# A change to a kernel

A Trainium2 kernel in raw Bass. Each change is traced through the code before it is run; then its result is given, and at the end why.

## The inputs

From the reference program:

~~~python
D_MODEL = 1024
BATCH = 1
SEQ = 1024
DEPTH = 2
MIX_WIDTH = D_MODEL
A_WIDTH = MIX_WIDTH // 2
B_WIDTH = MIX_WIDTH - A_WIDTH
A_HEADS = 4
A_V_HEAD = A_WIDTH // A_HEADS
A_QK_HEAD = A_V_HEAD // 2
B_HEAD = 64
B_Q_HEADS = B_WIDTH // B_HEAD
B_KV_HEADS = 2
B_REP = B_Q_HEADS // B_KV_HEADS
GRID_W = 64
ROPE_THETA = 10000.0
NUM_BUCKETS = 32
MAX_DISTANCE = 128
Q_BLOCK = 128
EPS = 1e-6
SPLIT_SIZES = [A_WIDTH, A_WIDTH, A_WIDTH, A_WIDTH,
               B_WIDTH, B_KV_HEADS * B_HEAD, B_KV_HEADS * B_HEAD, B_WIDTH]
IN_COLS = sum(SPLIT_SIZES)
SPLIT_POINTS = [int(v) for v in np.cumsum(SPLIT_SIZES)[:-1]]
D_MIX = D_MODEL
A_WIDTH_2 = D_MIX // 2
A_GROUPS = 8
A_GDIM = A_WIDTH_2 // A_GROUPS
CHUNK = 128
B_HEADS = 8
HEAD_DIM = (D_MIX - A_WIDTH_2) // B_HEADS
B_WIDTH_2 = B_HEADS * HEAD_DIM
IDX_HEADS = 8
IDX_DIM = HEAD_DIM
TOPK_MAX = 256
LN_EPS = 1e-5
ALPHA = (2.0 * DEPTH) ** 0.25
BETA = (8.0 * DEPTH) ** -0.25
D_IN = sum(SPLITS)
_drawn_inputs = setup_inputs
def setup_inputs(seed=0):
    out = dict(first_inputs(seed))
    for name, value in second_inputs(seed + 1).items():
        if name != "x":
            out[name + "_2"] = value
    return out
def setup_inputs(seed=0):
    import zlib
    import numpy as np
    out = dict(_drawn_inputs(seed))
    spreads = {}
    factors = {'q_norm_g': 8.0,
     'k_norm_g': 8.0,
     'v_norm_g_2': 31.692,
     'v_norm_b_2': 29.407,
     'b_spatial_2': 8.0}
    for name, (base, spread) in spreads.items():
        noise = np.random.default_rng([zlib.crc32(name.encode()), seed]).standard_normal(out[name].shape)
        drawn = base * np.exp(spread * noise) if base else spread * noise
        out[name] = __import__('jax').numpy.asarray(drawn.astype(out[name].dtype))
    for name, factor in factors.items():
        out[name] = (out[name] * factor).astype(out[name].dtype)
    return out
~~~

## The kernel

This version passes the check below. Parts that the changes do not touch are left out, as marked.

~~~python
import math
from contextlib import ExitStack
import numpy as np
import concourse.bass as bass
from concourse import mybir
ALU = mybir.AluOpType
ACT = mybir.ActivationFunctionType
F32 = mybir.dt.float32
F32R = mybir.dt.float32r
I32 = mybir.dt.int32
BF16 = mybir.dt.bfloat16
I16 = mybir.dt.int16
U16 = mybir.dt.uint16
AX = mybir.AxisListType.X
P = 128
BANK = 512
D = 1024
S = 1024
# ... lines 19 to 21 left out
DEPTH = 2
HD = 64
A_HEADS = 4
B_HEADS = 8
# ... lines 26 to 31 left out
ALPHA = (2.0 * DEPTH) ** 0.25
MASKED = -1e30
EARLY = 2
_named = {}
def unique(name):
    _named[name] = _named.get(name, 0) + 1
# ... lines 38 to 47 stand in the diff
        self.sems.append(s)
        return s
    def sems_of(self, name, n):
        return [self.sem(f"{name}{i}") for i in range(n)]
# ... lines 52 to 66 stand in the diff
        def _(sp):
            for s in Phase.stale:
                sp.sem_clear(s)
    for s in Phase.stale:
        nc.release_semaphore(s)
    Phase.stale = []
class Steps:
    def __init__(self, eng, sem):
        self.eng, self.sem, self.n = eng, sem, 0
    def __call__(self, ins):
        self.n += 1
        ins.then_inc(self.sem, 1)
        self.eng.wait_ge(self.sem, self.n)
# ... lines 80 to 99 left out
def layer_constants():
    init = [0.8 - 0.6 * math.exp(-0.3 * l) for l in range(DEPTH)]
# ... lines 102 to 106 left out
def build(nc, a, out):
    with ExitStack() as ctx:
        def sb(name, shape, dt=F32, c=ctx):
            return c.enter_context(nc.sbuf_tensor(unique(name), shape, dt))
        ps = ctx.enter_context(nc.psum_tensor("ps", [P, 8, BANK], F32))
# ... lines 112 to 114 left out
        env = dict(ps=ps, ident=ident, ones_mean=ones_mean, nhalf=nhalf, sb=sb,
                   xcur=nc.dram_tensor("xcur", [S, D], F32, kind="Internal").ap(),
                   bias_rows=nc.dram_tensor("bias_rows", [A_HEADS, 2 * S], F32, kind="Internal"),
                   bias_tiles=nc.dram_tensor("bias_tiles", [A_HEADS * P, 2 * S - P], F32, kind="Internal").ap(),
                   gates=nc.dram_tensor("gates", [2, 8, P, BANK], F32, kind="Internal").ap(),
# ... lines 120 to 129 left out
        hh, hl = both_halves(nc, hs)
        early = early_chunks(nc, a, hs, "w_in", 0, 2048)
        opening_phase(nc, a, env, a["x"], env["g_cols"][:, 0, :], hh, hl, early)
        for l in range(DEPTH):
            hs, hh, hl, early = first_layer(nc, a, env, l, hs, hh, hl, early, a["x"] if l == 0 else env["xcur"],
                                            env["xcur"])
        first.close()
        for l in range(DEPTH):
            hs, hh, hl, early = second_layer(nc, a, env, l, hs, hh, hl, early, out if l == DEPTH - 1 else env["xcur"])
        hs.close()
        clear_stale(nc)
def opening_phase(nc, a, env, x_from, gain_cols, hh, hl, early):
# ... lines 142 to 149 left out
    with ExitStack() as c:
        def sb(name, shape, dt=F32):
            return c.enter_context(nc.sbuf_tensor(unique(name), shape, dt))
# ... lines 153 to 175 left out
        with Phase(nc) as ph:
            (zeroed, made, cond_in, lam_loaded, pos_in, bias_in, kept_in, mult, copied, stored, bent, dotted, exped,
             reduced, waved, own) = [ph.sem(n) for n in (
# ... lines 179 to 181 left out
            (sums, var_ready, rstd_ready, rows_ready, turned, gained, lo_done) = [ph.sem(n) for n in (
                "sums", "var_ready", "rstd_ready", "rows_ready", "turned", "gained", "lo_done")]
            @ph.sync
            def _(sp):
                for t in range(T):
                    sp.dma_start(xt[:, t, :], x_from[t * P:(t + 1) * P, :]).then_inc(x_in[t], 16)
# ... lines 188 to 195 left out
                for e, name in enumerate(("q_norm_g", "k_norm_g")):
                    sp.dma_start(env["qk_gain"][:, :, e, :], a[name].unsqueeze(0).broadcast_to([P, DEPTH, HD])).then_inc(
                        kept_in, 16)
                for ch, (tile, sem) in enumerate(early.slots):
                    sp.dma_start(tile, early.weights(ch)).then_inc(sem, 16)
# ... lines 201 to 219 left out
            def _(act):
# ... lines 221 to 229 left out
                act.dma_start(lam_in[:, :, :, :].rearrange("p l a d -> p l (a d)"),
                              a["diff_lambda"].rearrange("l a d -> l (a d)").unsqueeze(0).broadcast_to(
                                  [P, DEPTH, 4 * HD])).then_inc(lam_loaded, 16)
                act.dma_start(consts[:, :, :],
                              a["layer_constants"].unsqueeze(0).broadcast_to([P, DEPTH, 2])).then_inc(lam_loaded, 16)
# ... lines 235 to 273 left out
            def _(dve):
# ... lines 275 to 284 left out
                def split(u):
# ... lines 286 to 288 left out
                    nc.vector.scalar_tensor_tensor(hl[:, k, dst], ps[:, u % 4, :], gain_cols[:, k:k + 1],
                                                   hh[:, k, dst].bitcast(F32), ALU.mult, ALU.subtract).then_inc(lo_done, 1)
# ... lines 291 to 305 left out
                pairs = lam_in[:, :, :, :].rearrange("p l (c two) d -> p (l c) two d", two=2)
# ... lines 307 to 325 left out
class Early:
    def __init__(self, nc, tile, weights):
        self.weights, self.tile = weights, tile
        self.slots = [(tile[:, i, :], nc.alloc_semaphore(unique("early_in"))) for i in range(EARLY)]
# ... lines 330 to 336 left out
def first_project_phase(nc, a, env, l, hh, hl, bq, bkv, aq, ak, av, cos_sin, qk_gain, early):
    ps = env["ps"]
    R = 4
    BQ, BKV, GATE_A, GATE_B, AV, AQ, AK = range(7)
# ... lines 341 to 344 left out
    gates = (GATE_A, GATE_B)
# ... lines 346 to 354 left out
    with ExitStack() as c:
        def sb(name, shape, dt=F32):
            return c.enter_context(nc.sbuf_tensor(unique(name), shape, dt))
# ... lines 358 to 379 left out
        with Phase(nc) as ph:
            w_in, ada_in = ph.sems_of("w_in", R), ph.sems_of("ada_in", 2)
            (hi_done, lo_done, bank_done, act_emptied, dve_emptied, tanh_done, gate_out, ada_used, ada_out, squared,
             summed, powed, own) = [ph.sem(n) for n in (
# ... lines 384 to 390 left out
            def _(sp):
                for ch in range(C):
# ... lines 393 to 398 left out
                    for i, gate in enumerate(gates):
                        if ch == opens(gate) + R:
                            for b in range(8):
                                sp.wait_ge(dve_emptied, dve_base[gate] + b + 1)
                                sp.dma_start(env["gates"][i, b], into[gate][:, b, :]).then_inc(gate_out, 16)
# ... lines 404 to 410 left out
            def _(act):
# ... lines 412 to 441 left out
                def square(u):
                    t, j = units[u]
                    n = items[j][1] * HD
                    sem, value = emptied_at(BQ if j == 0 else BKV, t)
                    act.wait_ge(sem, value)
# ... lines 447 to 559 left out
            def _(pe):
                for ch in range(C):
# ... lines 562 to 565 left out
                    for b in range(8):
                        if k == 0 and g >= 1:
                            sem, value = emptied_at(g - 1, b)
                            pe.wait_ge(sem, value)
# ... lines 570 to 582 left out
def heads_phase(nc, env, tag, groups, queries, group_of, y_of, bias=None, load=(), ahead=(), gating=()):
    causal = bias is not None
    ps, ident = env["ps"], env["ident"]
    QB, RING, SLOTS, NS = 4, 16, 4, 4
    NP = len(group_of)
# ... lines 588 to 601 left out
    def keys(g):
        return (query_tile(g) + 1) * P if causal else S
    def ring_at(slot):
        return sum(keys(g) for g in range(slot))
    def tiles(n):
        return QB * (half_of(n) + 1) if causal else T
    def tile_lo(n, j):
        return max(0, j - QB * half_of(n)) * P if causal else 0
    stacks = []
    for p in range(NP):
# ... lines 612 to 618 left out
    for z, (_, at) in enumerate(stacks):
# ... lines 620 to 627 left out
    rank = {e: i for i, e in enumerate([e for e in order if e[0] == "attn"])}
    moved = {e: i + 1 for i, e in enumerate([e for e in order if e[0] == "stack"])}
    last_tile = [number["attn", n, tiles(n) - 1] + 1 for n in range(NSB)]
    last_rank = [rank["attn", n, tiles(n) - 1] + 1 for n in range(NSB)]
    stack_of = {what: z for z, (what, _) in enumerate(stacks)}
    with ExitStack() as c:
        def sb(name, shape, dt=F32):
            return c.enter_context(nc.sbuf_tensor(unique(tag + name), shape, dt))
        key_st = sb("key_stack", [P, NG, 2, S], F32R)
# ... lines 637 to 642 stand in the diff
        atl = sb("attn_t_lo", [P, SLOTS, BANK], F32R)
# ... lines 644 to 651 stand in the diff
        def scale_of(z):
            return 1.0 if stacks[z][0][0] == "k" else HD ** -0.5
        def bank(e):
            return 4 + number[e] % 3
# ... lines 656 to 659 left out
                return ps[:, pair:pair + 2, 0:kn // 2]
            return ps[:, pair, 0:kn]
        def row_view(row, g):
            kn = keys(g)
# ... lines 664 to 670 stand in the diff
                 "th_done", "tl_done", "pv_done", "o_read", "o_sum", "y_done", "zeroed", "biased", "mixed")]
            y_in = ph.sem(tag + "y_in")
            @ph.sync
            def _(sp):
                for dst, src in load:
                    sp.dma_start(dst, src).then_inc(y_in, 16)
                for dst, src, sem in ahead:
                    sp.dma_start(dst, src).then_inc(sem, 16)
            @ph.block.scalar
            def _(act):
                def take(e):
# ... lines 682 to 690 left out
                    kk, lo = rank[e], tile_lo(e[1], e[2])
                    if kk >= SLOTS:
                        act.wait_ge(pv_done, kk - SLOTS + 1)
                    nc.scalar.activation(ath[:, kk % SLOTS, lo:], ps[:, bank(e), lo:], ACT.Copy).then_inc(th_done, 1)
                def close(n):
                    rows = slice((n % 2) * HD, (n % 2 + 1) * HD)
                    act.wait_ge(pv_done, last_rank[n])
                    if n >= 1:
                        act.wait_ge(o_sum, n)
                    nc.scalar.activation(o_hi[rows, :], ps[0:HD, 7, :], ACT.Copy).then_inc(o_read, 1)
                    if n >= 1:
                        act.wait_ge(y_done, n)
                    nc.scalar.activation(o_lo[rows, :], ps[HD:2 * HD, 7, :], ACT.Copy).then_inc(o_read, 1)
# ... lines 704 to 723 left out
            def _(dve):
                def take(e):
# ... lines 726 to 735 left out
                    if kk >= SLOTS:
                        dve.wait_ge(pv_done, kk - SLOTS + 1)
# ... lines 738 to 770 left out
            def _(pool):
                def close(n):
                    rows = slice((n % 2) * HD, (n % 2 + 1) * HD)
                    pool.wait_ge(o_read, 2 * n + 2)
                    pool.wait_ge(normed, min(QB * n + READ, NB))
                    nc.gpsimd.tensor_tensor(o_lo[rows, :], o_lo[rows, :], o_hi[rows, :], ALU.add).then_inc(o_sum, 1)
# ... lines 777 to 780 left out
                    nc.gpsimd.tensor_tensor(y, y, o_lo[rows, :], ALU.mult).then_inc(y_done, 1)
                    pool.wait_ge(y_done, n + 1)
                def gate(z):
# ... lines 784 to 786 left out
                    nc.gpsimd.tensor_tensor(y, y, total, ALU.mult).then_inc(mixed, 1)
# ... lines 788 to 799 left out
            def _(pe):
                def turn(e):
                    i = number[e]
                    if i >= 3:
# ... lines 804 to 806 left out
                        else:
                            pe.wait_ge(tl_done, rank[before] + 1)
# ... lines 809 to 825 left out
                def product(e):
# ... lines 827 to 829 left out
                    kk, lo = rank[e], tile_lo(n, j)
# ... lines 831 to 834 left out
                    if j == 0 and n >= 1:
                        pe.wait_ge(o_read, 2 * n)
                    nc.tensor.matmul(ps[:, 7, lo:], v, ath[:, kk % SLOTS, lo:], start=(j == 0), stop=False)
                    nc.tensor.matmul(ps[:, 7, lo:], v, atl[:, kk % SLOTS, lo:], start=False,
                                     stop=(j == tiles(n) - 1)).then_inc(pv_done, 1)
                def scores(g):
# ... lines 841 to 849 left out
                    w = BANK if not causal else kn // 2 if kn > BANK else max(kn, 2 * P)
# ... lines 851 to 858 left out
                for g in range(START, END + 1):
                    for e in plan.get(g - 2, []):
                        product(e)
                    if g % 2 and 0 <= g + 1 < NB:
# ... lines 863 to 868 stand in the diff
    NB, NSB = T * A_HEADS, 2 * A_HEADS
    START, END = -2, NB + 13
    plan = {g: [] for g in range(START, END + 1)}
    for h in range(A_HEADS):
# ... lines 873 to 878 left out
    rank = {e: i for i, e in enumerate([e for e in order if e[0] == "attn"])}
# ... lines 880 to 882 left out
    def multiplied_all(n):
        return rank["attn", n, T - 1] + 1
# ... lines 885 to 887 left out
    with ExitStack() as c:
        def sb(name, shape, dt=F32):
            return c.enter_context(nc.sbuf_tensor(unique("a_" + name), shape, dt))
# ... lines 891 to 909 left out
        with Phase(nc) as ph:
            (nat_hi, nat_lo, v_hi, v_lo, turned, scored, shifted, exped, inverted, ratio_done, scaled, combined,
             th_done, tl_done, pv_done, o_read, mean_done, sq4_done, var_done, pow_done, diag_done, spread, o_scaled,
             y_done) = [ph.sem("a_" + n) for n in (
# ... lines 914 to 942 left out
            def _(act):
                def take(e):
# ... lines 945 to 953 left out
                    if kk >= SLOTS:
                        act.wait_ge(pv_done, kk - SLOTS + 1)
                    nc.scalar.activation(ath[:, kk % SLOTS, :], ps[:, bank(e), :], ACT.Copy).then_inc(th_done, 1)
                def read_out(n):
                    act.wait_ge(pv_done, multiplied_all(n))
                    if n >= 2:
                        act.wait_ge(y_done, n - 1)
                    nc.scalar.activation(osb[:, n % 2, :], ps[:, 6, :], ACT.Copy, scale=gain).then_inc(o_read, 1)
                    if n >= 1:
                        act.wait_ge(mean_done, n)
                    nc.scalar.activation(osq[:, :], ps[:, 6, :], ACT.Square).then_inc(o_read, 1)
# ... lines 965 to 974 left out
                for g in range(START, END + 1):
# ... lines 976 to 982 left out
                    if i == 3 and 0 <= h < A_HEADS:
                        if h >= 2:
                            act.wait_ge(pv_done, multiplied_all(2 * (h - 2) + 1))
# ... lines 986 to 1058 left out
            def _(pool):
# ... lines 1060 to 1076 left out
                def gate(n):
# ... lines 1078 to 1081 left out
                    nc.gpsimd.tensor_tensor(y, osb[:, n % 2, :].rearrange("p (t c) -> p t c", c=P),
                                            gate_at(n), ALU.mult).then_inc(y_done, 1)
# ... lines 1084 to 1091 left out
            def _(pe):
                def turn(e):
                    i = number[e]
                    if i >= 2:
# ... lines 1096 to 1098 left out
                        else:
                            pe.wait_ge(tl_done, rank[before] + 1)
# ... lines 1101 to 1113 left out
                def product(e):
# ... lines 1115 to 1117 left out
                    kk, h = rank[e], n // 2
# ... lines 1119 to 1121 left out
                    if j == 0 and n >= 1:
                        pe.wait_ge(o_read, 2 * n)
# ... lines 1124 to 1127 left out
                    nc.tensor.matmul(ps[:, 6, :], v_l, p_h, start=False, stop=(j == T - 1)).then_inc(pv_done, 1)
# ... lines 1129 to 1143 left out
                def mean(n):
                    pe.wait_ge(o_read, 2 * n + 2)
# ... lines 1146 to 1155 left out
                for g in range(START, END + 3):
# ... lines 1157 to 1159 left out
                        scores(g)
                    if due(g, 12) is not None:
                        mean(due(g, 12))
                    if due(g, 14) is not None:
# ... lines 1164 to 1170 stand in the diff
    R, FIRST = 3, 3
    DVE_FULL = K // 2 if rms else 0
    raw, full, rows_of = free[0:R], free[R], free[R + 1:R + len(post)]
    O = len(opened)
    xt, yt, nt = late[0:4], late[4:6], late[6:8]
    with ExitStack() as c:
        def sb(name, shape, dt=F32):
            return c.enter_context(nc.sbuf_tensor(unique(name), shape, dt))
# ... lines 1179 to 1182 left out
        mv = sb("o_mv", [P, 2, T, 2])
        rstd = sb("o_rstd", [P, 2, T])
        nb = sb("o_shift", [P, 2, T])
        emits = {s: [] for s in range(T + 4)}
# ... lines 1187 to 1193 stand in the diff
                 "rows_in", "src_hi", "src_lo", "w_hi", "w_lo", "prod_done", "freed", "x_new", "normed", "rows_done",
                 "turned", "full_act", "full_dve", "out_hi", "out_lo", "own")]
            squared, var_done, root, shifted = [ph.sems_of(n, 2) for n in ("squared", "var_done", "root", "shifted")]
            part_in, mod_bias, mod_sum, mod_taken, gate_out = [ph.sem(n) for n in (
# ... lines 1198 to 1200 left out
            def raw_of(k):
                return opened[k][0] if k < O else raw[(k - O) % R]
            def pair(t):
                return ps[:, 2 * (t % 3):2 * (t % 3) + 2, :].rearrange("p b n -> p (b n)")
            def by_tile(chunk):
                return chunk.rearrange("p (t c) -> p t c", c=P)
            def stat(row, e, t):
# ... lines 1208 to 1213 stand in the diff
                    sp.dma_start(raw_of(k), w_out(k)).then_inc(w_in[(k - O) % R], 16)
                    if k == O + R - 1:
                        for line, src in zip(rows_of, post[1:]):
                            sp.dma_start(line, src).then_inc(rows_in, 16)
                        if mod is not None:
                            sp.dma_start(full, row(a["b_ada_2"][mod, 2 * D:])).then_inc(mod_bias, 16)
                if mod is not None:
                    sp.wait_ge(w_lo, K)
                    for i in range(R):
                        sp.dma_start(raw[i], env["ada_sums"][mod, :, i * D:(i + 1) * D]).then_inc(part_in, 16)
                sp.wait_ge(src_lo, K)
                for t in range(4):
                    sp.dma_start(xt[t], x_from[tokens(t), :]).then_inc(x_in[t], 16)
                if early is not None:
                    for ch, (tile, sem) in enumerate(early.slots):
                        sp.dma_start(tile, early.weights(ch)).then_inc(sem, 16)
                for t in range(T):
                    if t == 2 and mod is not None:
                        sp.wait_ge(mod_taken, 4)
                        sp.dma_start(env["gate_rows"][mod], raw[0]).then_inc(gate_out, 16)
                    sp.wait_ge(x_new, t + 1)
                    sp.dma_start(x_to[tokens(t), :], xt[t % 4]).then_inc(stored[t % 4], 16)
                    if t + 4 < T:
                        if following is not None:
                            sp.wait_ge(rows_done, t + 1)
                        sp.wait_ge(stored[t], 16)
                        sp.dma_start(xt[t], x_from[tokens(t + 4), :]).then_inc(x_in[t], 16)
                for t in range(4):
                    sp.wait_ge(stored[t], 32)
                if mod is not None:
                    sp.wait_ge(gate_out, 16)
            @ph.block.scalar
            def _(act):
# ... lines 1247 to 1266 left out
                def emit(t):
                    scale, shift = following[0], following[1]
                    act.wait_ge(turned, t + 1)
                    if t == 0 and mod is not None:
# ... lines 1271 to 1273 left out
                    for k in range(K - DVE_FULL):
                        ins = nc.scalar.activation(full[:, k * P:(k + 1) * P], ps[:, 6 + k // 4, k % 4 * P:(k % 4 + 1) * P],
                                                   ACT.Identity, scale=scale[:, k:k + 1],
                                                   bias=0.0 if shift is None else shift[:, k:k + 1])
                    ins.then_inc(full_act, 1)
                    act.wait_ge(full_act, t + 1)
                    if DVE_FULL:
# ... lines 1281 to 1289 stand in the diff
                    else:
                        act.wait_ge(w_in[(k - O) % R], 16 * ((k - O) // R + 1))
                    nc.scalar.activation(wh[:, k, :], raw_of(k), ACT.Copy).then_inc(w_hi, 1)
                for s in range(T + 4):
                    if rms:
                        if s < T:
                            square_y(s)
                        if following is not None and not centred and 1 <= s <= T:
# ... lines 1298 to 1302 left out
                    if following is not None and 1 <= s <= T:
                        norm_x(s - 1)
            @ph.block.vector
            def _(dve):
# ... lines 1307 to 1343 left out
                def emit(t):
# ... lines 1345 to 1361 left out
                    nc.vector.tensor_tensor(hl[:, :, tokens(t)], full.rearrange("p (k c) -> p k c", c=P),
                                            hh[:, :, tokens(t)].bitcast(F32), ALU.subtract).then_inc(out_lo, 1)
# ... lines 1364 to 1383 left out
                for s in range(T + 4):
# ... lines 1385 to 1398 left out
                    else:
# ... lines 1400 to 1406 left out
                        if 1 <= s <= T:
                            finish_ln(s - 1)
                            if following is not None:
# ... lines 1410 to 1417 left out
            @ph.block.gpsimd
            def _(pool):
# ... lines 1420 to 1423 left out
                for s in range(T + 1):
                    if s < T:
                        power(0, s)
                    if following is not None and s >= 1:
                        power(1, s - 1)
            @ph.block.tensor
            def _(pe):
                def multiply(t, ks):
                    for k in ks:
                        pe.wait_ge(src_lo, k + 1)
                        pe.wait_ge(w_lo, k + 1)
                        s_h, s_l = hh[:, k, tokens(t)], hl[:, k, tokens(t)]
# ... lines 1436 to 1442 left out
                def turn(t):
                    if following is None:
                        return
                    pe.wait_ge(rows_done, t + 1)
                    if t == 0 and mod is not None:
                        pe.wait_ge(mod_taken, 4)
                    if t >= 1:
                        pe.wait_ge(full_act, t)
                        if DVE_FULL:
                            pe.wait_ge(full_dve, t)
                    for k in range(K):
# ... lines 1454 to 1459 stand in the diff
                            multiply(t, [lag - t])
                if mod is not None:
                    pe.wait_ge(part_in, 16 * R)
# ... lines 1463 to 1468 left out
                for t in range(FIRST, T):
                    pe.wait_ge(freed, t - 2)
                    multiply(t, range(K // 2))
                    if t == 3 and mod is not None:
# ... lines 1473 to 1489 left out
def both_halves(nc, c):
    hh = c.enter_context(nc.sbuf_tensor(unique("hh"), [P, K, S], F32R, side="right"))
    hl = c.enter_context(nc.sbuf_tensor(unique("hl"), [P, K, S], F32R, side="right"))
    return hh, hl
def early_chunks(nc, a, c, name, l, c0):
    tile = c.enter_context(nc.sbuf_tensor(unique("w_early"), [P, EARLY, BANK], F32, side="right"))
    return Early(nc, tile, lambda ch: a[name][l, ch * P:(ch + 1) * P, c0:c0 + BANK])
def opening_rows(nc, c, w_out):
    tile = c.enter_context(nc.sbuf_tensor(unique("o_raw"), [P, 2, D], F32, side="right"))
    return [(tile[:, i, :], w_out(i), nc.alloc_semaphore(unique("opened"))) for i in range(2)]
def first_layer(nc, a, env, l, hs, hh, hl, early, x_from, x_to):
    following = ExitStack()
    with ExitStack() as outer:
        def sb(name, shape, dt=F32, c=outer):
            return c.enter_context(nc.sbuf_tensor(unique(name), shape, dt))
        aq = sb("aq", [P, T, 512])
        bq = sb("bq", [P, T, 512])
        bkv = sb("bkv", [P, T, 256])
        with ExitStack() as qs:
            ak = sb("ak", [P, T, 512], c=qs)
            av = sb("av", [P, T, 512], c=qs)
            first_project_phase(nc, a, env, l, hh, hl, bq, bkv, aq, ak, av, env["cos_sin"], env["qk_gain"][:, l],
                                early)
            hs.close()
            diff_phase(nc, env, aq, ak, av, [env["gates"][0, n] for n in range(2 * A_HEADS)],
                       env["neg_lam"][:, l:l + 1], env["g_sub"][:, l:l + 1], l == 0)
        y_b = sb("y_b", [P, 4, S])
        def w_out(k):
# ... lines 1518 to 1524 stand in the diff
                    load=[(y_b[:, n // 2, n % 2 * BANK:(n % 2 + 1) * BANK], env["gates"][1, n]) for n in range(8)],
                    ahead=opening)
        rs.close()
        if l == DEPTH - 1:
# ... lines 1529 to 1531 left out
        hh, hl = both_halves(nc, following)
        early = early_chunks(nc, a, following, *(("w_in", l + 1, 2048) if l < DEPTH - 1 else ("w_in_2", 0, 2688)))
        closing_phase(nc, a, env,
                      lambda k: aq[:, :, k * P:(k + 1) * P] if k < 4 else y_b[:, k - 4, :].rearrange("p (t c) -> p t c", c=P),
                      w_out, x_from, x_to, hh, hl,
# ... lines 1537 to 1543 stand in the diff
    R = 4
    Q_IDX, V, KEYS = range(3)
    columns = [[(2688, 512)], [(512, 512)], [(2048, 2 * HD), (3144, 2 * HD)]]
    width = [sum(n for _, n in parts) for parts in columns]
    into = {Q_IDX: [q_idx], V: [v], KEYS: [kv, k_wide]}
# ... lines 1549 to 1554 left out
    with ExitStack() as c:
        def sb(name, shape, dt=F32):
            return c.enter_context(nc.sbuf_tensor(unique(name), shape, dt))
        raw = early.ring(sb("w_raw", [P, R - EARLY, BANK]), R)
# ... lines 1559 to 1564 left out
        with Phase(nc) as ph:
            w_in = ph.sems_of("w_in", R)
            hi_done, lo_done, bank_done, act_emptied, dve_emptied, own = [ph.sem(n) for n in (
# ... lines 1568 to 1587 left out
            @ph.block.scalar
            def _(act):
                def loads_before(ch):
                    return sum(len(columns[i // K]) for i in range(ch % R, ch + 1, R) if i >= EARLY)
                for ch in range(C):
                    n = width[ch // K]
                    if ch < EARLY:
                        act.wait_ge(early.slots[ch][1], 16)
# ... lines 1596 to 1613 left out
            def _(dve):
# ... lines 1615 to 1623 left out
                def rotate_queries(t):
                    sem, value = emptied(Q_IDX, t)
                    dve.wait_ge(sem, value)
# ... lines 1627 to 1629 left out
                def statistics(t):
                    sem, value = emptied(V, t)
                    dve.wait_ge(sem, value)
# ... lines 1633 to 1663 left out
            def _(pe):
                for ch in range(C):
# ... lines 1666 to 1669 left out
                    for b in range(8):
                        if k == 0 and g >= 1:
                            sem, value = emptied(g - 1, b)
                            pe.wait_ge(sem, value)
# ... lines 1674 to 1679 left out
def select_project_phase(nc, a, env, l, hh, hl, q, kv, v, v_mean, v_rstd, bs, y, masks, mask_at, early):
    ps, rope2 = env["ps"], env["rope2"]
    R = 3
    Q, GATE_B, GATE_A, U = range(4)
# ... lines 1684 to 1686 left out
    FIRST, BITS, HALF_RANGE = TOPK // P, 16, 1 << 16
# ... lines 1688 to 1698 left out
    with ExitStack() as c:
        def sb(name, shape, dt=F32):
            return c.enter_context(nc.sbuf_tensor(unique(name), shape, dt))
# ... lines 1702 to 1728 left out
        with Phase(nc) as ph:
            w_in = ph.sems_of("w_in", R)
            (hi_done, lo_done, bank_done, emptied, tanh_done, gated, rows_in, v_ready, turned, k_turned, own, keys_ready,
             counted, judged, moved, pool_own, above, spatial_w_in, spatial_b_in, masked, mixed, weighed,
             mixed_out) = [ph.sem(n) for n in (
# ... lines 1734 to 1756 left out
            def _(act):
# ... lines 1758 to 1789 left out
                for ch in range(C):
                    if ch < EARLY:
                        act.wait_ge(early.slots[ch][1], 16)
# ... lines 1793 to 1814 left out
                for z, (p, h) in enumerate(units):
                    act.wait_ge(mixed, z + 1)
# ... lines 1817 to 1819 left out
            def _(dve):
# ... lines 1821 to 1862 left out
                for half in range(2):
                    if half:
                        dve.wait_ge(moved, 2 * BITS)
                    for j, qb in enumerate(BY_ACT):
                        last = mark(low_halves(qb, negcut[:, j:j + 1], ALU.add) if half else order_bits(qb))
                    after(last)
                    nc.vector.memset(negcut[:, :], 0.5 - HALF_RANGE / 2 if half else 0.5).then_inc(keys_ready, 1)
                    for qb in BY_DVE:
                        last = mark(low_halves(qb, column(cut, qb), ALU.subtract) if half else order_bits(qb))
                    after(last)
                    last = mark(nc.vector.memset(cut[:, 0:4], HALF_RANGE / 2 - 0.5 if half else -0.5))
# ... lines 1874 to 1886 left out
                for qb in BY_DVE:
                    last = count(qb, column(cut, qb), scores(qb), ALU.is_gt)
                after(last)
                mark(nc.vector.tensor_scalar(count_of[:, 0:4], count_of[:, 0:4], -1.0, float(TOPK), ALU.mult, ALU.add))
                last = mark(nc.vector.tensor_scalar(minus[:, 0:4], cut[:, 0:4], -1.0, None, ALU.mult))
                after(last)
                for i, qb in enumerate([3, 2, 7, 4, 6, 5]):
                    n = (qb + 1) * P
                    equal, negative = work[:, 0, 0:n], column(minus, qb)
                    rank = work[:, 0, BANK:BANK + n] if n <= BANK else rank_row[:, 0:n]
# ... lines 1897 to 1969 left out
            def _(pe):
# ... lines 1971 to 1992 left out
                for z, (p, h) in enumerate(units):
# ... lines 1994 to 1999 left out
                    mm.then_inc(mixed, 1)
def index_phase(nc, env, q_idx, k_idx, q_st, masks, mask_at, early):
# ... lines 2002 to 2004 left out
    NP = B_HEADS // 2
    with ExitStack() as c:
        def sb(name, shape, dt=F32):
            return c.enter_context(nc.sbuf_tensor(unique(name), shape, dt))
# ... lines 2009 to 2021 left out
        with Phase(nc) as ph:
            (staged, turned, ev_act, ev_dve, scaled, sc_done, relued, summed, cut, zeroed) = [
                ph.sem(n) for n in ("staged", "turned", "ev_act", "ev_dve", "scaled", "sc_done", "relued", "summed",
                                    "cut", "zeroed")]
            @ph.sync
            def _(sp):
                for ch, (tile, sem) in enumerate(early.slots):
                    sp.dma_start(tile, early.weights(ch)).then_inc(sem, 16)
# ... lines 2030 to 2078 left out
            def _(pe):
# ... lines 2080 to 2088 left out
                pe.wait_ge(ev_dve, NP + 1)
# ... lines 2090 to 2103 left out
def second_layer(nc, a, env, l, hs, hh, hl, early, x_to):
    following = ExitStack()
    with ExitStack() as outer:
        def sb(name, shape, dt=F32, c=outer):
            return c.enter_context(nc.sbuf_tensor(unique(name), shape, dt))
# ... lines 2109 to 2113 left out
        inner = outer.enter_context(ExitStack())
        q = sb("q2", [P, T, 512], c=inner)
        kv = sb("kv2", [P, T, 2 * HD], c=inner)
        masks = sb("masks", [P, mask_at(T)], c=inner)
        late = outer.enter_context(ExitStack())
        v = sb("v2", [P, T, 512], c=late)
        v_mean = sb("v_mean", [P, T], c=late)
        v_var = sb("v_var", [P, T], c=late)
        bs = sb("s_b", [P, K // 2, P], c=late)
        with ExitStack() as xs:
            q_idx = sb("q_idx", [P, T, 512], c=xs)
            k_wide = sb("k_idx", [P, T, 2 * HD], c=xs)
            index_project_phase(nc, a, env, l, hh, hl, q_idx, kv, k_wide, v, v_mean[:, :], v_var[:, :], early)
            early = early_chunks(nc, a, hs, "w_in_2", l, 1536)
            index_phase(nc, env, q_idx, k_wide[:, :, HD - B_HEADS:], q_st, masks, mask_at, early)
        select_project_phase(nc, a, env, l, hh, hl, q, kv, v, v_mean, v_var[:, :], bs, y, masks, mask_at, early)
        hs.close()
        def w_out(k):
# ... lines 2132 to 2138 stand in the diff
                    gating=[(v[:, 4 * h:4 * h + 4, p * P:(p + 1) * P], bs[:, p, :].unsqueeze(1).broadcast_to([P, 4, P]),
                             y[:, p, h * BANK:(h + 1) * BANK].rearrange("p (c t) -> p c t", t=P))
                            for p in range(4) for h in range(2)])
        rs.close()
        late.close()
        inner.close()
        last = l == DEPTH - 1
        hh, hl = both_halves(nc, following)
        early = None if last else early_chunks(nc, a, following, "w_in_2", l + 1, 2688)
        spare = sb("closing_rows", [P, 7, D])
        cols = env["mod_cols"][:, min(l + 1, DEPTH - 1), :, :]
        closing_phase(nc, a, env, lambda k: y[:, k, :].rearrange("p (t c) -> p t c", c=P), w_out, env["xcur"], x_to, hh, hl,
# ... lines 2151 to 2157 stand in the diff
        "w_spatial_2", "b_spatial_2", "w_out_2", "ln_g_2", "ln_b_2"]
_CONSTS = {"onehot": bucket_onehot, "cos_sin": rope_tables, "layer_constants": layer_constants,
           "inv_freq": inv_freq}
_LAYOUT = {"w_spatial_2": lambda v: v.transpose(0, 3, 1, 2),
           "x": lambda v: v.reshape(S, D),
           "pre_norm_g": lambda v: v.reshape(DEPTH, K, P).transpose(2, 0, 1),
# ... lines 2164 to 2167 left out
_LAYOUT["b_ada_cols"] = lambda v: v[:, :2 * D].reshape(DEPTH, 2 * K, P).transpose(2, 0, 1)
def kernel(**inputs):
# ... lines 2170 to 2174 left out
    Phase.stale = []
# ... lines 2176 to 2188 left out
~~~

## The check

Each version is built for the chip and then run in the instruction-level simulator with its race detector on. The run must end, and the outputs must be finite and agree with the reference within bounds. A version can fail by a data race, a semaphore race, a deadlock, NaN or inf, wrong values, a read of memory that it has not written, or a refusal by the build. The simulator fills memory that was never written with NaN and refuses most reads of bytes that still belong to an earlier tile.

## Change 1, to the kernel above

~~~diff
--- before.py
+++ after.py
@@ -38,10 +38,12 @@
     return name if _named[name] == 1 else f"{name}_{_named[name]}"
 class Phase:
     stale = []
-    def __init__(self, nc):
-        self.nc, self.ctx, self.sems = nc, ExitStack(), []
+    def __init__(self, nc, joins=None, continued=False):
+        self.nc, self.joins, self.continued = nc, joins, continued
+        self.ctx = joins.ctx if joins else ExitStack()
+        self.sems = joins.sems if joins else []
     def __enter__(self):
-        self.block = self.ctx.enter_context(self.nc.Block())
+        self.block = self.joins.block if self.joins else self.ctx.enter_context(self.nc.Block())
         return self
     def sem(self, name):
         s = self.nc.alloc_semaphore(unique(name))
@@ -52,15 +54,22 @@
     def sync(self, program):
         @self.block.sync
         def _(sp):
-            for s in Phase.stale:
-                sp.sem_clear(s)
+            if not self.joins:
+                for s in Phase.stale:
+                    sp.sem_clear(s)
             program(sp)
     def __exit__(self, *exc):
+        if self.continued and exc[0] is None:
+            return
         self.ctx.close()
         if exc[0] is None:
             for s in Phase.stale:
                 self.nc.release_semaphore(s)
             Phase.stale = self.sems
+class Seam:
+    def __init__(self, ph, pv_done, products, o_read, y_done, pairs, mixed, gates):
+        self.ph, self.pv_done, self.products, self.o_read = ph, pv_done, products, o_read
+        self.y_done, self.pairs, self.mixed, self.gates = y_done, pairs, mixed, gates
 def clear_stale(nc):
     with nc.Block() as block:
         @block.sync
@@ -637,6 +646,8 @@
         query_st = sb("query_stack", [P, 2, 2, S], F32R)
         vv = sb("values", [P, NG, T, P], F32R)
         pr = sb("prob", [P, ring_at(RING)])
+        if causal:
+            o_hi, o_lo = sb("o_hi", [P, BANK]), sb("o_lo", [P, BANK])
         stg = sb("stage", [P, NG, T, 2 * HD])
         zero = sb("zero", [P, 1])
         ath = sb("attn_t_hi", [P, SLOTS, BANK], F32R)
@@ -644,8 +655,8 @@
         nm = sb("neg_max", [P, NS])
         sums = sb("sums", [P, NS])
         rr = sb("recip", [P, NS])
-        o_hi = sb("o_hi", [P, BANK])
-        o_lo = sb("o_lo", [P, BANK])
+        if not causal:
+            o_hi, o_lo = sb("o_hi", [P, BANK]), sb("o_lo", [P, BANK])
         def stack(z):
             what, i = stacks[z][0]
             return key_st[:, i, :, :] if what == "k" else query_st[:, i % 2, :, :]
@@ -664,7 +675,7 @@
             return row.rearrange("p (b n) -> p b n", b=2) if kn > BANK else row
         def prob(g):
             return pr[:, ring_at(g % RING):ring_at(g % RING) + keys(g)]
-        with Phase(nc) as ph:
+        with Phase(nc, continued=True) as ph:
             (staged, turned, stk_hi, stk_lo, v_hi, v_lo, scored, shifted, exped, recip, normed, th_done, tl_done,
              pv_done, o_read, o_sum, y_done, zeroed, biased, mixed) = [ph.sem(tag + n) for n in (
                  "staged", "turned", "stk_hi", "stk_lo", "v_hi", "v_lo", "scored", "shifted", "exped", "recip", "normed",
@@ -863,6 +874,7 @@
                         scores(g + 1)
                     for e in plan[g]:
                         turn(e)
+        return Seam(ph, pv_done, len(rank), o_read, y_done, NP, mixed, len(gating))
 def diff_phase(nc, env, aq, ak, av, gate_tiles, neg_lam, gain, first):
     ps, ident = env["ps"], env["ident"]
     QB, ROWS0, ROWS1, SLOTS, NS, NS0 = 4, 10, 3, 4, 4, 16
@@ -1164,7 +1176,7 @@
                         widen(due(g, 14))
                     for e in plan.get(g, []):
                         turn(e)
-def closing_phase(nc, a, env, source, w_out, x_from, x_to, hh, hl, late, free, post, following, opened, early, mod):
+def closing_phase(nc, a, env, source, w_out, x_from, x_to, hh, hl, late, free, post, following, opened, early, mod, seam):
     ps, ident = env["ps"], env["ident"]
     rms = post[0] == "rms"
     centred = following is not None and following[2]
@@ -1187,7 +1199,7 @@
         if following is not None:
             for t in range(T):
                 emits[t + 2].append(t)
-        with Phase(nc) as ph:
+        with Phase(nc, joins=seam.ph) as ph:
             w_in, x_in, stored = ph.sems_of("w_in", R), ph.sems_of("x_in", 4), ph.sems_of("stored", 4)
             (rows_in, src_hi, src_lo, w_hi, w_lo, prod_done, freed, x_new, normed, rows_done, turned, full_act,
              full_dve, out_hi, out_lo, own) = [ph.sem(n) for n in (
@@ -1208,6 +1220,7 @@
                 return row[:, e, t:t + 1]
             @ph.sync
             def _(sp):
+                sp.wait_ge(seam.pv_done, seam.products)
                 for k in range(O, K):
                     if k >= O + R:
                         sp.wait_ge(w_lo, k - R + 1)
@@ -1281,9 +1294,13 @@
                         act.wait_ge(full_dve, t + 1)
                     nc.scalar.activation(hh[:, :, tokens(t)], full.rearrange("p (k c) -> p k c", c=P),
                                          ACT.Copy).then_inc(out_hi, 1)
+                act.wait_ge(seam.pv_done, seam.products)
+                act.wait_ge(seam.mixed, seam.gates)
                 for k in range(K):
                     if k == K - O:
                         act.wait_ge(w_lo, O)
+                    if k == 1:
+                        act.wait_ge(seam.y_done, 4 * seam.pairs)
                     nc.scalar.activation(by_tile(hh[:, k, :]), source(k), ACT.Copy).then_inc(src_hi, 1)
                     if k < O:
                         act.wait_ge(opened[k][1], 16)
@@ -1454,6 +1471,7 @@
                         mm = nc.tensor.transpose(ps[:, 6 + k // 4, k % 4 * P:(k % 4 + 1) * P],
                                                  nt[t % 2][:, k * P:(k + 1) * P], ident[:, :])
                     mm.then_inc(turned, 1)
+                pe.wait_ge(seam.o_read, 8 * seam.pairs)
                 for lag in range(K + FIRST - 1):
                     for t in range(FIRST):
                         if 0 <= lag - t < K:
@@ -1518,7 +1536,7 @@
             return a["w_out"][l, k * P:(k + 1) * P, :]
         rs = ExitStack()
         opening = opening_rows(nc, rs, w_out)
-        heads_phase(nc, env, "b_", [(bkv[:, :, i * HD:(i + 1) * HD], bkv[:, :, P + i * HD:P + (i + 1) * HD])
+        seam = heads_phase(nc, env, "b_", [(bkv[:, :, i * HD:(i + 1) * HD], bkv[:, :, P + i * HD:P + (i + 1) * HD])
                                     for i in range(2)],
                     lambda p: bq[:, :, p * P:(p + 1) * P], [0, 0, 1, 1],
                     lambda h, half: y_b[(h % 2) * HD:(h % 2 + 1) * HD, h // 2, half * BANK:(half + 1) * BANK],
@@ -1537,7 +1555,7 @@
                       late=rows_of_1024(aq, y_b), free=rows_of_1024(bq, bkv),
                       post=("rms", row(a["post_norm_g"][l])), following=(scale, shift, centred),
                       opened=[(tile, sem) for tile, _, sem in opening], early=early,
-                      mod=0 if l == DEPTH - 1 else None)
+                      mod=0 if l == DEPTH - 1 else None, seam=seam)
     return following, hh, hl, early
 def index_project_phase(nc, a, env, l, hh, hl, q_idx, kv, k_wide, v, v_mean, v_var, early):
     ps = env["ps"]
@@ -2132,7 +2150,7 @@
             return a["w_out_2"][l, k * P:(k + 1) * P, :]
         rs = ExitStack()
         opening = opening_rows(nc, rs, w_out)
-        heads_phase(nc, env, "x_", [(kv[:, :, 0:HD], kv[:, :, HD:2 * HD])],
+        seam = heads_phase(nc, env, "x_", [(kv[:, :, 0:HD], kv[:, :, HD:2 * HD])],
                     lambda p: q[:, :, p * P:(p + 1) * P], [0] * (B_HEADS // 2),
                     lambda h, half: y[(h % 2) * HD:(h % 2 + 1) * HD, 4 + h // 2, half * BANK:(half + 1) * BANK],
                     bias=lambda qb: masks[:, mask_at(qb):mask_at(qb + 1)], ahead=opening,
@@ -2151,7 +2169,7 @@
                       late=rows_of_1024(y), free=rows_of_1024(spare),
                       post=("ln", row(a["ln_g_2"][l]), row(a["ln_b_2"][l]), env["gate_rows"][l]),
                       following=None if last else (cols[:, 1, :], cols[:, 0, :], True),
-                      opened=[(tile, sem) for tile, _, sem in opening], early=early, mod=None if last else l + 1)
+                      opened=[(tile, sem) for tile, _, sem in opening], early=early, mod=None if last else l + 1, seam=seam)
     return following, hh, hl, early
 _INS = ["x", "rel_bias", "pre_norm_g", "w_in", "diff_lambda", "diff_subln_g", "q_norm_g", "k_norm_g", "w_out",
         "post_norm_g", "c_2", "positions_2", "w_ada_2", "b_ada_2", "w_in_2", "v_norm_g_2", "v_norm_b_2",
~~~

### Trace

1. The hunks in order.
 - `Phase` gains `joins` and `continued`. A joined phase shares the block, context and `sems` list. A continued exit returns early.
 - `Phase.sync` clears stale semaphores only when the phase is not joined.
 - `Seam` is a record of semaphores and counts.
 - In `heads_phase`, `o_hi, o_lo` (2 KiB each) move to just after `prob` when causal, and keep their late place otherwise.
 - `heads_phase` opens its phase with `continued=True` and returns a `Seam`.
 - `closing_phase` takes `seam` and joins the phase.
 - New sync wait: `pv_done`, before the `raw` loads.
 - New scalar waits: `pv_done` and `mixed` before the loop, `y_done` at `k == 1`.
 - New tensor wait: `o_read`, before the first `multiply`.
 - Both callers pass `seam`.

2. Phase bookkeeping. The heads entry creates the block, and its sync program clears the previous phase's `stale`. The heads exit meets `if self.continued and exc[0] is None: return`, so neither the block nor `stale` changes. The joined phase appends to the same list. Its sync program skips the clear, and `stale` still holds only the phase before heads, so no heads semaphore is cleared under a wait. Its exit closes the shared context, releases the old stale set, and makes the joint list stale for the next block. The printed lines between the two calls open no other block. Each engine's program is now registered twice on one block; whether the builder accepts that is not visible, and the printed lines give no ground against it. Heads has 21 semaphores and closing about 40, so with the old stale set the total stays below the 256 on the core, of which some are reserved.

3. Final counts. `pv_done` gets one increment per `product(e)`, and `products = len(rank)` counts exactly the "attn" events. For `y_done`, `close(n)` increments once and waits `pool.wait_ge(y_done, n + 1)`. Eight heads by two halves give n = 0..15, so the total is 16, equal to `4 * 4`. `o_read` gets two per n, as `2 * n + 2` shows, so 32, equal to `8 * 4`. For `mixed`, the printed gate line increments once per z, giving 8 in the second layer; the first layer has no gating, so the wait is for 0 and trivial. The three gate lines before it are left out; the list also holds `biased`, so a second increment on `mixed` is not implied. No wait exceeds the total it can reach on the printed lines.

4. Does sync write `raw` too early? In the first layer `raw` and `full` lie in `bq`. In the second, `spare` (28 KiB) lies over `q`, `kv` and the start of `masks`. Their readers are the staging copies, the query transposes, the copy and subtraction that fill `vv`, and the score bias, all upstream of the last product. `sp.wait_ge(seam.pv_done, seam.products)` covers the whole chain. The opening rows were loaded ahead into their own tile.

5. PSUM. `pair(t)` uses banks 0 to 5 for t = 0..2. Heads used 0 to 3 for scores, 4 to 6 for transposes and 7 for products. Readers of banks 0 to 6 finished before the probabilities and `ath`/`atl` existed, which the products needed. Bank 7 is read by `close`, and the tensor queue waits for `o_read` 32 before its first closing matmul. The later `turn` into banks 6 and 7 comes after that on the same queue. No bank conflict is left.

6. Scalar's first write: can `hh[:, 0]` land on a live heads buffer? On the right, `hh` and `hl` are 32 KiB each and the early tile 4 KiB. With 208 KiB usable (the SBUF page), placed from the top, `hh` is about 176 to 208, `hl` 144 to 176 and the early tile 140 to 144. E stands for the permanent left tensors, whose full list is left out.
 First layer: `aq`, `bq`, `bkv`, `y_b` take 56. Then `key_st` 16, `query_st` 16, `vv` 8, `pr` 64, `stg` 8, `ath` 8, `atl` 8 end at 184+E, and `o_hi, o_lo` run to about 188+E. That is `hh` index 2 or later. The `k == 1` wait for `y_done` 16 precedes every such write. `hh[:, 0]` at 176 to 180 can meet only `stg`, `zero`, `ath` or `atl`, all finished at the last `pv_done`.

7. Second layer. `y` 32, `q` 16, `kv` 4, `masks` at most 18, `v` 16, `bs` 2 give about 88+E. `key_st` 8, `query_st` 16, `vv` 4 give 116+E. `pr` over two heads of 36 key tiles is 36 KiB, so 152+E. The moved `o_hi, o_lo` are then at 152+E to 156+E, inside `hl` index 2 or later. Could `hl[:, 0]` be written before `y_done`? It could, but it is at 144 to 148, below them. `hl[:, 2]` follows the third `src_hi`, provided the left-out split lines wait on it as their names say, and that is after the `y_done` wait. In the old place the pair would have stood near 176+E, close to `hh[:, 0]`, which explains the move.

8. Weight halves. In the second layer they follow `spare`, over about 60+E to 124+E, which includes `v` and `bs` at about 70 to 88+E. Gpsimd reads these in `gate`. The first `wh` write is on scalar after `act.wait_ge(seam.mixed, seam.gates)`, and the low half follows `w_hi`. In the first layer they cover `key_st`, `query_st`, `vv` and part of `pr`, all done at `pv_done`.

9. Sources. First layer: k = 0..3 reads `aq`, which heads does not write; k = 4..7 reads `y_b`, multiplied by gpsimd and covered by `y_done`. Second layer: k = 0 reads `y[:, 0]`, finished by `mixed`; k = 4..7 is covered by `y_done`. `hh[:, 6:8]` over the opening rows keeps its guard `act.wait_ge(w_lo, O)`.

10. The other engines. Sync's `xt` and early loads follow `src_lo` K. Gpsimd's closing program begins with `power(0, s)`, fed by closing statistics and queued behind its heads work. Vector's opening lines are left out; the visible ones consume scalar products. Cycle check: scalar waits for gpsimd `y_done`, whose last `close` needs `o_read` from scalar's own earlier instructions and `normed`, already produced. Tensor waits for the same `o_read`. No loop forms.

11. Weighing. The riskiest new access is the copy into `hh` and the `hl` split over `o_hi, o_lo` while gpsimd finishes its last `close`; `act.wait_ge(seam.y_done, 4 * seam.pairs)` together with the moved allocation closes it. What remains is the left-out gate and vector lines and the double registration on one block. A data race would be the likeliest failure, but a pass is expected.

Verdict before the run: it passes the check (chance of passing: 77 in 100).

### Result

The version passed the check. It also gave the right result on a Trainium2 chip.

## Why change 1 passed

A near version failed with a data race:

~~~text
RaceCondition: Single-core race (core 0)
WRITE(hh_4) without proper synchronization with prior op WRITE(x_o_hi) which is Activation instruction #1895, but this WRITE is only synchronized with Activation instructions through #1894.
Prior Instruction I-24574 : ACT Activation wait:S[x_o_sum]>=15 out=[dt.float32@x_o_hi_set+32768:[[512, 64], [1, 512]]] in=[dt.float32@ps_set+3584:[[4096, 64], [1, 512]], 0, 1, 0] func=ActivationFunctionType.Copy  update:S[x_o_read]++1
Current Instruction I-26706 : ACT Activation wait:S[x_mixed]>=8 out=[dt.float32r@hh_4_set:[[8192, 128], [1, 1024]]] in=[dt.float32@y2_set:[[8192, 128], [1, 1024]], 0, 1, 0] func=ActivationFunctionType.Copy  update:S[src_hi_3]++1
~~~

From that version to this one:

~~~diff
--- before.py
+++ after.py
@@ -39,6 +39,6 @@
 class Phase:
     stale = []
-    def __init__(self, nc, joins=None, open=False):
-        self.nc, self.joins, self.open = nc, joins, open
+    def __init__(self, nc, joins=None, continued=False):
+        self.nc, self.joins, self.continued = nc, joins, continued
         self.ctx = joins.ctx if joins else ExitStack()
         self.sems = joins.sems if joins else []
@@ -60,5 +60,5 @@
             program(sp)
     def __exit__(self, *exc):
-        if self.open and exc[0] is None:
+        if self.continued and exc[0] is None:
             return
         self.ctx.close()
@@ -647,4 +647,6 @@
         vv = sb("values", [P, NG, T, P], F32R)
         pr = sb("prob", [P, ring_at(RING)])
+        if causal:
+            o_hi, o_lo = sb("o_hi", [P, BANK]), sb("o_lo", [P, BANK])
         stg = sb("stage", [P, NG, T, 2 * HD])
         zero = sb("zero", [P, 1])
@@ -654,6 +656,6 @@
         sums = sb("sums", [P, NS])
         rr = sb("recip", [P, NS])
-        o_hi = sb("o_hi", [P, BANK])
-        o_lo = sb("o_lo", [P, BANK])
+        if not causal:
+            o_hi, o_lo = sb("o_hi", [P, BANK]), sb("o_lo", [P, BANK])
         def stack(z):
             what, i = stacks[z][0]
@@ -674,5 +676,5 @@
         def prob(g):
             return pr[:, ring_at(g % RING):ring_at(g % RING) + keys(g)]
-        with Phase(nc, open=True) as ph:
+        with Phase(nc, continued=True) as ph:
             (staged, turned, stk_hi, stk_lo, v_hi, v_lo, scored, shifted, exped, recip, normed, th_done, tl_done,
              pv_done, o_read, o_sum, y_done, zeroed, biased, mixed) = [ph.sem(tag + n) for n in (
~~~

The easiest break is the closing loop's first write, `hh[:, 0]`. It runs after `act.wait_ge(seam.mixed, seam.gates)` but before `act.wait_ge(seam.y_done, 4 * seam.pairs)`, which stands at `k == 1`. At that point the last `close` may be unfinished.

The near version shows it. `x_o_hi`, then placed after `atl`, shared bytes with `hh_4`. Activation's own copy into `x_o_hi` (wait `x_o_sum>=15`, so n = 15) was followed by the copy of `y2` into `hh_4` under `x_mixed>=8`. No wait confirmed that the first write had finished. The deciding rule comes from the message: an Activation write must be synchronized with a prior Activation write to the same bytes, though both are on one engine. The Trainium skill calls ScalarE's queue strict FIFO. The Pool add in `close`, which reads `o_hi`, was likely exposed too.

Here the causal `o_hi, o_lo` follow `prob`. With E for the unprinted left tensors and `hh` taken at 176 to 208 KiB, they move from about 172+E–176+E to 152+E–156+E, below `hh` and over later `hl` slices. Those, provided the left-out split lines wait on `src_hi`, are written after `y_done` reaches 16, and Pool's last `close` needs `o_read` 32, so both Activation copies have completed. The other edits only rename `open`.

The trace in hindsight. Step 7 decided it: it placed the moved pair away from `hh[:, 0]` and saw why it was moved.

Step 7's "near 176+E" is the end of the old pair: 152+E plus `stg` 4, `ath` 8 and `atl` 8 KiB gives a start of 172+E. Its "close to `hh[:, 0]`" says too little: the message shows `x_o_hi` sharing bytes with that write.

Step 11 names only "while gpsimd finishes its last `close`"; the reported prior writer is Activation itself, copying into `x_o_hi`.

Steps 2, 3, 7 and 10 leaned on left-out lines or unseen builder behaviour: registering each engine twice on one block, the gate lines, the split's waits and vector's opening lines. The pass settles that the build accepts the double registration and that the checker finds no fault there. E and the exact addresses remain unprinted.

To carry over. When a joined phase lets a new tile reuse an earlier phase's bytes, compute which old buffers lie under the writes issued before the completion wait, and include earlier writes by the same engine.
